# Two-layer mixing trunk with retention, pooling, spatial gating and convolutional FFN

A Trainium2 kernel in Tile, and a series of changes to it. Each change is traced through the code, then its result is given.

The kernel keeps eight [128, 512] residual tiles X in SBUF, features on partitions and tokens along the free dimension, and runs DEPTH = 2 layers of mixing followed by ffn. Weights stream through W: the sync queue loads a raw slot, the scalar engine rounds it to an F32R hi part, the vector engine forms lo, and mm3 sums three matmul products per slice in PSUM. Norm feeds scaled copies of X forward and applies the token statistics later, through nm.tok or nm.bc. Working tiles rotate through 45 units of 2 KiB under one tag, eight PSUM banks and small pools, while Tile derives waits from the reads and writes of each tile. Retention heads go through scores, ymix, yvar and ycat; the three branches meet in cat, which oproj adds back to X.

## The inputs

The reference program's inputs, by name, type and shape:

~~~text
x: float32 [1, 512, 1024]
norm1_g: float32 [2, 1024]
w_in: float32 [2, 1024, 2816]
a_vnorm_g: float32 [2, 256]
a_ws: float32 [2, 4, 128, 128]
a_bs: float32 [2, 4, 128]
b_w: float32 [2, 4, 64, 64]
b_scale: float32 [2, 256]
c_norm_g: float32 [2, 512]
w_out: float32 [2, 1024, 1024]
norm2_g: float32 [2, 1024]
w_up: float32 [2, 1024, 5632]
conv_w: float32 [2, 3, 5632]
conv_b: float32 [2, 5632]
w_down: float32 [2, 2816, 1024]
final_g: float32 [1024]
~~~

## The kernel

This version passes the check below.

~~~python
from contextlib import ExitStack
import numpy as np
import concourse.bass as bass
import concourse.tile as tile
from concourse import mybir
from concourse._compat import with_exitstack
from concourse.masks import make_identity
F32 = mybir.dt.float32
F32R = mybir.dt.float32r
AF = mybir.ActivationFunctionType
ALU = mybir.AluOpType
AX = mybir.AxisListType
P = 128
D = 1024
T = 512
DEPTH = 2
KT = D // P
NT = T // P
AW = 256
CW = 512
HEADS = 8
DH = 64
CHUNK = 64
DFF = 2816
FT = DFF // P
NHALF = 2
FH = FT // NHALF
WINS = (2, 4, 8, 16)
EPS = 1e-6
C_N1, C_N2, C_VG, C_BS, C_CG, C_CW, C_CB = 0, 8, 16, 18, 20, 24, 24 + 3 * 2 * FT
LC = C_CB + 2 * FT
C_FG = DEPTH * LC
NV = C_FG + KT
SLOTS_PER_LAYER = 96
LOOK = 3
class Weights:
    def __init__(self, tc, ctx, wflat):
        self.nc = tc.nc
        self.w = wflat
        self.raw_pool = ctx.enter_context(tc.tile_pool(name="wraw", bufs=5))
        self.hi_pool = ctx.enter_context(tc.tile_pool(name="whi", bufs=LOOK + 2))
        self.lo_pool = ctx.enter_context(tc.tile_pool(name="wlo", bufs=LOOK + 2))
        self.n = DEPTH * SLOTS_PER_LAYER
        self.next = 0
        self.slots = {}
    def first(self, load_x):
        nc = self.nc
        for s in range(4):
            raw = self.raw_pool.tile([P, 2, T], F32, tag="raw", name=f"wr{s}")
            hi = self.hi_pool.tile([P, 2, T], F32R, tag="hi", name=f"wh{s}")
            lo = self.lo_pool.tile([P, 2, T], F32R, tag="lo", name=f"wl{s}")
            for i in range(2):
                r = raw[:, i]
                nc.sync.dma_start(out=r, in_=self.w[s, :, i * T : (i + 1) * T])
                load_x(2 * s + i)
                nc.scalar.copy(hi[:, i], r)
                nc.vector.tensor_tensor(out=lo[:, i], in0=r, in1=hi[:, i].bitcast(F32), op=ALU.subtract)
            self.slots[s] = tuple(t.rearrange("p a (b c) -> p (a b) c", c=P) for t in (hi, lo))
        self.next = 4
    def _emit(self, s):
        nc = self.nc
        src = self.raw_pool.tile([P, KT, P], F32, tag="raw", name=f"wr{s}")
        nc.sync.dma_start(out=src, in_=self.w[s].rearrange("p (k c) -> p k c", k=KT))
        hi = self.hi_pool.tile([P, KT, P], F32R, tag="hi", name=f"wh{s}")
        lo = self.lo_pool.tile([P, KT, P], F32R, tag="lo", name=f"wl{s}")
        nc.scalar.copy(hi, src)
        nc.vector.tensor_tensor(out=lo, in0=src, in1=hi.bitcast(F32), op=ALU.subtract)
        self.slots[s] = (hi, lo)
        self.slots.pop(s - LOOK - 2, None)
    def get(self, s):
        while self.next < min(self.n, s + LOOK + 1):
            self._emit(self.next)
            self.next += 1
        return self.slots[s]
@with_exitstack
def trunk(ctx: ExitStack, tc: tile.TileContext, xT, wflat, vec, ws_t, bias_t, bw, rope, dmask, cnt, sel, out):
    nc = tc.nc
    cp = ctx.enter_context(tc.tile_pool(name="const", bufs=1))
    lp = ctx.enter_context(tc.tile_pool(name="layer", bufs=1))
    up = ctx.enter_context(tc.tile_pool(name="units", bufs=45))
    pp = ctx.enter_context(tc.tile_pool(name="padded", bufs=4))
    sp = ctx.enter_context(tc.tile_pool(name="small", bufs=4))
    qsp = ctx.enter_context(tc.tile_pool(name="qs", bufs=4))
    psp = ctx.enter_context(tc.tile_pool(name="ps", bufs=8, space=bass.MemoryType.PSUM))
    W = Weights(tc, ctx, wflat)
    def U(name, dt=F32, cols=T):
        return up.tile([P, cols], dt, tag="u", name=name)
    def PS(name):
        return psp.tile([P, T], F32, tag="ps", name=name)
    def f(ap):
        return ap.bitcast(F32)
    def split(src, name, cols=T):
        hi = U(name + "h", F32R, cols)
        lo = U(name + "l", F32R, cols)
        nc.scalar.copy(hi, src)
        nc.vector.tensor_tensor(out=lo, in0=src, in1=f(hi), op=ALU.subtract)
        return hi, lo
    X = []
    vecs = cp.tile([P, NV], F32, name="vecs")
    ident = cp.tile([P, P], F32, name="ident")
    make_identity(nc, ident)
    ones = cp.tile([P, 1], F32, name="ones")
    nc.vector.memset(ones, 1.0)
    eps = cp.tile([P, 1], F32, name="eps")
    nc.vector.memset(eps, EPS)
    selt = cp.tile([P, 2], F32, name="selt")
    nc.gpsimd.dma_start(out=selt, in_=sel)
    cntt = cp.tile([P, 2, 17], F32, name="cntt")
    nc.gpsimd.dma_start(out=cntt, in_=cnt)
    dmp = ctx.enter_context(tc.tile_pool(name="dm", bufs=3))
    def rsqrt(src, n, scale, name):
        m = sp.tile([P, n], F32, tag="rm", name=name + "m")
        nc.vector.tensor_scalar(out=m, in0=src, scalar1=scale, scalar2=EPS, op0=ALU.mult, op1=ALU.add)
        r0 = sp.tile([P, n], F32, tag="r0", name=name + "a")
        nc.scalar.activation(out=r0, in_=src, func=AF.Sqrt, scale=scale, bias=eps)
        nc.vector.reciprocal(r0, r0)
        nc.vector.tensor_tensor(out=m, in0=m, in1=r0, op=ALU.mult)
        nc.vector.tensor_tensor(out=m, in0=m, in1=r0, op=ALU.mult)
        nc.vector.tensor_scalar(out=m, in0=m, scalar1=-0.5, scalar2=1.5, op0=ALU.mult, op1=ALU.add)
        r = sp.tile([P, n], F32, tag="rr", name=name + "r")
        nc.vector.tensor_tensor(out=r, in0=r0, in1=m, op=ALU.mult)
        return r
    class Norm:
        def __init__(self, name, col):
            self.name, self.col = name, col
            self.h, self.l = [], []
            self.s = None
        def feed(self, k, parts=True):
            n = f"{self.name}_{k}"
            if parts:
                g = vecs[:, self.col + k : self.col + k + 1]
                hi = U(n + "h", F32R)
                lo = U(n + "l", F32R)
                nc.scalar.activation(out=hi, in_=X[k], func=AF.Identity, scale=g)
                nc.vector.scalar_tensor_tensor(out=lo, in0=X[k], scalar=g, in1=f(hi), op0=ALU.mult, op1=ALU.subtract)
                self.h.append(hi)
                self.l.append(lo)
            sq = U(n + "q")
            nc.scalar.activation(out=sq, in_=X[k], func=AF.Square)
            if k == 0:
                self.s = sq
            elif k == KT - 1:
                self.last = sq
            else:
                nc.gpsimd.tensor_tensor(out=self.s, in0=self.s, in1=sq, op=ALU.add)
        def stats(self):
            n = self.name
            ss = PS(n + "ss")
            for b in range(NT):
                bs = slice(b * P, (b + 1) * P)
                nc.tensor.matmul(ss[:, b : b + 1], self.s[:, bs], ones, start=True, stop=False)
                nc.tensor.matmul(ss[:, b : b + 1], self.last[:, bs], ones, start=False, stop=True)
            self.tok = rsqrt(ss[:, :NT], NT, 1.0 / D, n)
        def spread(self, copy=True):
            n = self.name
            rb = PS(n + "rb")
            for b in range(NT):
                nc.tensor.matmul(
                    rb[:, b * P : (b + 1) * P],
                    self.tok[:, b : b + 1].to_broadcast([P, P]),
                    ident,
                    start=True,
                    stop=True,
                )
            self.bc = rb
            if copy:
                self.bc = U(n + "bc")
                nc.scalar.copy(self.bc, rb)
    def mm3(ps, wt, k, xh, xl, first, last):
        hi, lo = wt
        nc.tensor.matmul(ps, hi[:, k, :], xh, start=first, stop=False)
        nc.tensor.matmul(ps, hi[:, k, :], xl, start=False, stop=False)
        nc.tensor.matmul(ps, lo[:, k, :], xh, start=False, stop=last)
    def proj(name, s, hs, ls, order=range(KT)):
        wt = W.get(s)
        ps = PS(name)
        order = list(order)
        for i, k in enumerate(order):
            mm3(ps, wt, k, hs[k], ls[k], i == 0, i == KT - 1)
        return ps
    def token_proj(name, s0, nslots, ncols, hs, ls):
        per = D // ncols
        pack = T // ncols
        full = [PS(f"{name}{b}") for b in range(NT // pack)]
        banks = [full[b // pack][:, (b % pack) * ncols : (b % pack + 1) * ncols] for b in range(NT)]
        for i in range(nslots):
            hi, lo = W.get(s0 + i)
            hi = hi.rearrange("p k c -> p (k c)").rearrange("p (k c) -> p k c", c=ncols)
            lo = lo.rearrange("p k c -> p (k c)").rearrange("p (k c) -> p k c", c=ncols)
            for kk in range(per):
                k = i * per + kk
                for b in range(NT):
                    o = banks[b]
                    bs = slice(b * P, (b + 1) * P)
                    nc.tensor.matmul(o, hs[k][:, bs], hi[:, kk, :], start=k == 0 and b % pack == 0, stop=False)
                    nc.tensor.matmul(o, hs[k][:, bs], lo[:, kk, :], start=False, stop=False)
                    nc.tensor.matmul(o, ls[k][:, bs], hi[:, kk, :], start=False, stop=k == KT - 1 and b % pack == pack - 1)
        return banks
    def mixing(l, nm, nxt):
        base = l * SLOTS_PER_LAYER
        vc = l * LC
        hs, ls = nm.h, nm.l
        def col(c):
            return vecs[:, vc + c : vc + c + 1]
        wst = lp.tile([P, 4, P], F32, tag="wst", name=f"wst{l}")
        nc.gpsimd.dma_start(out=wst, in_=ws_t[l])
        nc.gpsimd.memset(wst[CHUNK:P, :, 0:CHUNK], 0.0)
        bit = lp.tile([P, 2, P], F32, tag="bit", name=f"bit{l}")
        nc.gpsimd.dma_start(out=bit, in_=bias_t[l])
        bwt = lp.tile([P, 2, P], F32, tag="bwt", name=f"bwt{l}")
        nc.gpsimd.dma_start(out=bwt, in_=bw[l])
        cosr, sinr = U(f"cos{l}"), U(f"sin{l}")
        nc.gpsimd.dma_start(out=cosr, in_=rope[0])
        nc.gpsimd.dma_start(out=sinr, in_=rope[1])
        vb = token_proj(f"v{l}_", base, 4, CW, hs, ls)
        nm.stats()
        V = []
        def v_begin():
            for b in range(NT):
                vf = U(f"vf{l}_{b}")
                nc.scalar.activation(out=vf, in_=vb[b], func=AF.Identity, scale=nm.tok[:, b : b + 1])
                V.append(vf)
        def v_center(bs):
            mus = []
            for b in bs:
                mu = sp.tile([P, HEADS], F32, tag="mu", name=f"mu{l}_{b}")
                mus.append(mu)
                nc.vector.reduce_sum(mu, V[b].rearrange("p (h e) -> p h e", h=HEADS), axis=AX.X)
            for b, mu in zip(bs, mus):
                nc.vector.tensor_scalar(out=mu, in0=mu, scalar1=1.0 / DH, scalar2=None, op0=ALU.mult)
            for b, mu in zip(bs, mus):
                v3 = V[b].rearrange("p (h e) -> p h e", h=HEADS)
                nc.vector.tensor_tensor(
                    out=v3, in0=v3, in1=mu.unsqueeze(2).to_broadcast([P, HEADS, DH]), op=ALU.subtract
                )
            for b in bs:
                V[b] = split(V[b], f"V{l}_{b}")
        def rotated(name, ps):
            t, w = U(name + "t"), U(name + "w")
            nc.vector.tensor_tensor(out=t, in0=ps, in1=cosr, op=ALU.mult)
            for i in range(4):
                j = i ^ 1
                nc.scalar.copy(w[32 * i : 32 * i + 32], ps[32 * j : 32 * j + 32])
            nc.vector.tensor_tensor(out=w, in0=w, in1=sinr, op=ALU.mult)
            nc.vector.tensor_tensor(out=t, in0=t, in1=w, op=ALU.add)
            return t
        halves = (slice(0, DH), slice(DH, P))
        QS = {}
        def q(p):
            ps = proj(f"q{l}_{p}", base + 4 + 2 * p, hs, ls)
            if p == 0:
                nm.spread()
                nc.vector.tensor_tensor(out=cosr, in0=cosr, in1=nm.bc, op=ALU.mult)
                nc.vector.tensor_tensor(out=sinr, in0=sinr, in1=nm.bc, op=ALU.mult)
                v_begin()
            t = rotated(f"rq{l}_{p}", ps)
            qs = [qsp.tile([P, 2, T], F32R, tag="qs", name=f"qs{l}_{p}_{o}") for o in range(2)]
            for o in range(2):
                a, b = halves[o], halves[1 - o]
                nc.scalar.copy(qs[o][a, 0], t[a])
                nc.vector.tensor_tensor(out=qs[o][a, 1], in0=t[a], in1=f(qs[o])[a, 0], op=ALU.subtract)
                nc.gpsimd.dma_start(out=f(qs[o])[b], in_=f(qs[o])[a])
            QS[p] = qs
        def k(p):
            qs = QS.pop(p)
            t = rotated(f"rk{l}_{p}", proj(f"k{l}_{p}", base + 5 + 2 * p, hs, ls))
            for o in range(2):
                a, b = halves[o], halves[1 - o]
                ks = U(f"ks{l}_{p}_{o}", F32R)
                nc.scalar.copy(ks[a], t[a])
                nc.vector.tensor_tensor(out=ks[b], in0=t[a], in1=f(ks)[a], op=ALU.subtract)
                stacks[2 * p + o] = qs[o], ks
        stacks = {}
        S = {}
        y_sb = {}
        yn = {}
        def scores(h):
            qs, ks = stacks.pop(h)
            dmt = dmp.tile([P, P + T], F32, tag="dm", name=f"dm{l}_{h}")
            nc.sync.dma_start(out=dmt, in_=dmask[h])
            res = []
            for i, blocks in enumerate((((0, 0, 512, 0),), ((1, 128, 384, 0),), ((3, 256, 256, 0), (2, 256, 256, 256)))):
                ps = PS(f"sc{l}_{h}_{i}")
                n = 0
                for j, t0, w, o in blocks:
                    js = slice(j * P, (j + 1) * P)
                    nc.tensor.matmul(ps[:, o : o + w], ks[:, js], qs[:, 0, t0 : t0 + w], start=True, stop=False)
                    nc.tensor.matmul(ps[:, o : o + w], ks[:, js], qs[:, 1, t0 : t0 + w], start=False, stop=True)
                    n = o + w
                sf = U(f"sf{l}_{h}_{i}", F32, n)
                if i < 2:
                    nc.vector.tensor_tensor(out=sf, in0=ps[:, :n], in1=dmt[:, P : P + n], op=ALU.mult)
                else:
                    nc.vector.tensor_tensor(
                        out=sf.rearrange("p (a t) -> p a t", a=2),
                        in0=ps.rearrange("p (a t) -> p a t", a=2),
                        in1=bass.AP(tensor=dmt.tensor, offset=dmt.offset, ap=[dmt.ap[0], [P, 2], [1, 256]]),
                        op=ALU.mult,
                    )
                res.append(split(sf, f"S{l}_{h}_{i}", n))
            S[h] = res
        def ymix(h):
            s = S.pop(h)
            ps = PS(f"y{l}_{h}")
            todo = ((0, 0, 0, 512, 0), (1, 1, 128, 384, 0), (2, 2, 256, 256, 256), (3, 2, 256, 256, 0))
            cs = slice(h * DH, (h + 1) * DH)
            for j, i, t0, w, o in todo:
                sh, sl = s[i]
                vh, vl = V[j]
                dst = ps[:DH, t0 : t0 + w]
                nc.tensor.matmul(dst, vh[:, cs], sh[:, o : o + w], start=j == 0, stop=False)
                nc.tensor.matmul(dst, vh[:, cs], sl[:, o : o + w], start=False, stop=False)
                nc.tensor.matmul(dst, vl[:, cs], sh[:, o : o + w], start=False, stop=j == 3)
            p, odd = divmod(h, 2)
            if not odd:
                y_sb[p] = U(f"ysb{l}_{p}")
            nc.scalar.copy(y_sb[p][odd * DH : odd * DH + DH], ps[:DH])
            if odd:
                ysq[p] = U(f"ysq{l}_{p}")
                nc.scalar.activation(out=ysq[p], in_=y_sb[p], func=AF.Square)
        ysq = {}
        yr = {}
        def yvar(p):
            sq = ysq.pop(p)
            vps = PS(f"yv{l}_{p}")
            for b in range(NT):
                nc.tensor.matmul(vps[:, 2 * b : 2 * b + 2], sq[:, b * P : (b + 1) * P], selt, start=True, stop=True)
            yr[p] = rsqrt(vps[:, : 2 * NT], 2 * NT, 1.0 / DH, f"yr{l}_{p}")
        def ycat(p):
            r = yr.pop(p)
            rb = PS(f"yb{l}_{p}")
            for b in range(NT):
                for o in range(2):
                    nc.tensor.matmul(
                        rb[o * DH : o * DH + DH, b * P : (b + 1) * P],
                        r[:, 2 * b + o : 2 * b + o + 1].to_broadcast([P, DH]),
                        ident,
                        start=True,
                        stop=True,
                    )
            y = y_sb.pop(p)
            nc.vector.scalar_tensor_tensor(out=y, in0=y, scalar=col(C_CG + p), in1=rb, op0=ALU.mult, op1=ALU.mult)
            g = yn.pop(p)
            nc.vector.tensor_tensor(out=g, in0=g, in1=y, op=ALU.mult)
            cat[4 + p] = split(g, f"c{l}_{4 + p}")
        cat = [None] * KT
        def gate(p):
            ps = proj(f"g{l}_{p}", base + 12 + p, hs, ls)
            g = U(f"gs{l}_{p}")
            nc.vector.tensor_tensor(out=g, in0=ps, in1=nm.bc, op=ALU.mult)
            nc.scalar.activation(out=g, in_=g, func=AF.Silu)
            yn[p] = g
        def pool(i):
            ps = proj(f"xb{l}_{i}", base + 18 + i, hs, ls)
            PAD = 16
            def padded(n):
                t = pp.tile([P, PAD + T], F32, tag="pad", name=f"{n}{l}_{i}")
                nc.gpsimd.memset(t[:, :PAD], 0.0)
                return t
            xb = padded("xbp")
            nc.vector.tensor_tensor(out=xb[:, PAD:], in0=ps, in1=nm.bc, op=ALU.mult)
            pooled = U(f"pl{l}_{i}")
            prev, win, g = xb, 1, 0
            while g < 2:
                cur = padded(f"s{win}_")
                lo = 0 if g == 0 else DH
                nc.vector.tensor_tensor(
                    out=cur[lo:P, PAD:], in0=prev[lo:P, PAD:], in1=prev[lo:P, PAD - win : PAD + T - win], op=ALU.add
                )
                win *= 2
                if win == WINS[2 * i + g]:
                    r = slice(g * DH, (g + 1) * DH)
                    nc.vector.scalar_tensor_tensor(
                        out=pooled[r], in0=cur[r, PAD:], scalar=cntt[r, i, 16:17], in1=xb[r, PAD:],
                        op0=ALU.mult, op1=ALU.subtract,
                    )
                    e = sp.tile([P, 16], F32, tag="edge", name=f"edge{l}_{i}{g}")
                    nc.vector.tensor_tensor(out=e[r], in0=cur[r, PAD : PAD + 16], in1=cntt[r, i, :16], op=ALU.mult)
                    nc.vector.tensor_tensor(out=pooled[r, :16], in0=e[r], in1=xb[r, PAD : PAD + 16], op=ALU.subtract)
                    g += 1
                prev = cur
            return pooled
        def poolmap(i, pooled):
            mp = PS(f"bm{l}_{i}")
            nc.tensor.matmul(mp, bwt[:, i, :], pooled, start=True, stop=True)
            yb = U(f"yb{l}_{i}")
            nc.scalar.activation(out=yb, in_=mp, func=AF.Identity, scale=col(C_BS + i))
            cat[2 + i] = split(yb, f"c{l}_{2 + i}")
        def va_begin():
            ab = token_proj(f"va{l}_", base + 16, 2, AW, hs, ls)
            sv = sp.tile([P, NT], F32, tag="sv", name=f"sv{l}")
            va = []
            for b in range(NT):
                v = U(f"va{l}_{b}", F32, AW)
                nc.scalar.activation(out=v, in_=ab[b], func=AF.Gelu_apprx_tanh, scale=nm.tok[:, b : b + 1])
                junk = U(f"vj{l}_{b}", F32, AW)
                nc.scalar.activation(out=junk, in_=v, func=AF.Square, accum_out=sv[:, b : b + 1])
                va.append(v)
            rv = rsqrt(sv, NT, 1.0 / AW, f"rv{l}")
            for b in range(NT):
                nc.vector.tensor_scalar(out=va[b], in0=va[b], scalar1=rv[:, b : b + 1], scalar2=None, op0=ALU.mult)
            return va
        def spatial(va):
            gp = [PS(f"sg{l}_{i}") for i in range(2)]
            for b in range(NT):
                for h in range(4):
                    nc.tensor.matmul(
                        gp[h // 2][(h % 2) * DH : (h % 2) * DH + DH, b * P : (b + 1) * P],
                        va[b][:, h * DH : (h + 1) * DH],
                        wst[:, h, :],
                        start=True,
                        stop=True,
                    )
            res = []
            for i in range(2):
                o = U(f"sgo{l}_{i}")
                nc.vector.scalar_tensor_tensor(
                    out=o.rearrange("p (b t) -> p b t", b=NT),
                    in0=gp[i].rearrange("p (b t) -> p b t", b=NT),
                    scalar=col(C_VG + i),
                    in1=bit[:, i, :].unsqueeze(1).to_broadcast([P, NT, P]),
                    op0=ALU.mult,
                    op1=ALU.add,
                )
                res.append(o)
            return res
        def acat(i, o):
            ps = proj(f"u{l}_{i}", base + 20 + i, hs, ls)
            u = U(f"us{l}_{i}")
            nc.vector.tensor_tensor(out=u, in0=ps, in1=nm.bc, op=ALU.mult)
            nc.scalar.activation(out=u, in_=u, func=AF.Gelu_apprx_tanh)
            nc.vector.tensor_tensor(out=u, in0=u, in1=o, op=ALU.mult)
            cat[i] = split(u, f"c{l}_{i}")
        q(0)
        k(0)
        v_center((0, 1))
        q(1)
        v_center((2, 3))
        k(1)
        scores(0)
        q(2)
        scores(1)
        k(2)
        ymix(0)
        scores(2)
        q(3)
        ymix(1)
        scores(3)
        k(3)
        ymix(2)
        scores(4)
        gate(0)
        ymix(3)
        scores(5)
        gate(1)
        yvar(0)
        ymix(4)
        scores(6)
        gate(2)
        ycat(0)
        ymix(5)
        scores(7)
        gate(3)
        yvar(1)
        ymix(6)
        va = va_begin()
        ycat(1)
        ymix(7)
        p0 = pool(0)
        yvar(2)
        p1 = pool(1)
        ycat(2)
        yvar(3)
        sg = spatial(va)
        acat(0, sg[0])
        poolmap(0, p0)
        ycat(3)
        acat(1, sg[1])
        poolmap(1, p1)
        ch, cl = [c[0] for c in cat], [c[1] for c in cat]
        order = (4, 5, 6, 2, 7, 0, 3, 1)
        banks = {}
        def oproj(m, a, b):
            if m not in banks:
                banks[m] = PS(f"o{l}_{m}")
            wt = W.get(base + 22 + m)
            for i in range(a, b):
                k = order[i]
                mm3(banks[m], wt, k, ch[k], cl[k], i == 0, i == KT - 1)
        oproj(0, 0, KT - 2)
        oproj(1, 0, KT - 2)
        for m in range(KT):
            oproj(m, KT - 2 if m < 2 else 0, KT)
            ps = banks[m]
            nc.vector.tensor_tensor(out=X[m], in0=X[m], in1=ps, op=ALU.add)
            nxt.feed(m)
    def ffn(l, nm, nxt, parts):
        base = l * SLOTS_PER_LAYER + 30
        vc = l * LC
        hs, ls = nm.h, nm.l
        s = base
        up_ps = [proj(f"up{l}_0_0", s, hs, ls)]
        nm.stats()
        up_ps.append(proj(f"up{l}_0_1", s + 1, hs, ls))
        nm.spread()
        for hf in range(NHALF):
            G = []
            for j in range(hf * FH, hf * FH + FH):
                c2 = []
                for which in range(2):
                    n = f"{l}_{j}_{which}"
                    ps = up_ps.pop(0) if up_ps else proj("up" + n, s, hs, ls)
                    s += 1
                    t = which * FT + j
                    w = [vecs[:, vc + C_CW + i * 2 * FT + t : vc + C_CW + i * 2 * FT + t + 1] for i in range(3)]
                    u = U("uu" + n)
                    nc.vector.tensor_tensor(out=u, in0=ps, in1=nm.bc, op=ALU.mult)
                    c = U("cc" + n)
                    nc.scalar.activation(
                        out=c, in_=u, func=AF.Identity, scale=w[2], bias=vecs[:, vc + C_CB + t : vc + C_CB + t + 1]
                    )
                    for d in (1, 2):
                        nc.vector.scalar_tensor_tensor(
                            out=c[:, d:], in0=u[:, : T - d], scalar=w[2 - d], in1=c[:, d:], op0=ALU.mult, op1=ALU.add
                        )
                    if which == 0:
                        nc.scalar.activation(out=c, in_=c, func=AF.Silu)
                    c2.append(c)
                nc.vector.tensor_tensor(out=c2[0], in0=c2[0], in1=c2[1], op=ALU.mult)
                G.append(split(c2[0], f"G{l}_{j}"))
            if hf == NHALF - 1:
                warm = sp.tile([P, 1], F32, tag="warm", name=f"warm{l}")
                nc.scalar.activation(out=warm, in_=eps, func=AF.Sqrt)
            for m in range(KT):
                ps = PS(f"dn{l}_{hf}_{m}")
                for k in range(FH):
                    i = m * FH + k
                    mm3(ps, W.get(s + i // KT), i % KT, G[k][0], G[k][1], k == 0, k == FH - 1)
                nc.vector.tensor_tensor(out=X[m], in0=X[m], in1=ps, op=ALU.add)
                if hf == NHALF - 1:
                    nxt.feed(m, parts)
            s += FH
    nm = Norm("n1_0", C_N1)
    nc.scalar.dma_start(out=vecs, in_=vec)
    def load_x(k):
        xt = cp.tile([P, T], F32, name=f"x{k}")
        nc.sync.dma_start(out=xt, in_=xT[k])
        X.append(xt)
        nm.feed(k)
    W.first(load_x)
    for l in range(DEPTH):
        n2 = Norm(f"n2_{l}", l * LC + C_N2)
        mixing(l, nm, n2)
        last = l == DEPTH - 1
        nm = Norm(f"n1_{l + 1}", C_FG if last else (l + 1) * LC + C_N1)
        ffn(l, n2, nm, not last)
    xg = []
    for k in range(2):
        xg.append(U(f"xg{k}"))
        nc.scalar.activation(out=xg[k], in_=X[k], func=AF.Identity, scale=vecs[:, C_FG + k : C_FG + k + 1])
    nm.stats()
    nm.spread(copy=False)
    rb = nm.bc
    bc = U("fbc")
    nc.scalar.copy(bc, rb)
    for k in reversed(range(KT)):
        o = U(f"fin{k}")
        if k < 2:
            nc.gpsimd.tensor_tensor(out=o, in0=xg[k], in1=bc, op=ALU.mult)
        else:
            nc.vector.scalar_tensor_tensor(
                out=o, in0=X[k], scalar=vecs[:, C_FG + k : C_FG + k + 1], in1=rb, op0=ALU.mult, op1=ALU.mult
            )
        nc.sync.dma_start(out=out[k], in_=o)
def _tables():
    f = np.float32
    half = DH // 2
    inv = f(10000.0) ** (-np.arange(half, dtype=f) / f(half))
    ang = (np.arange(T, dtype=f)[:, None] * inv[None, :]).astype(f)
    c, s = np.cos(ang).T, np.sin(ang).T
    rope = np.stack([np.tile(c, (4, 1)), np.tile(np.concatenate([-s, s]), (2, 1))]).astype(f)
    lg = np.log1p(-np.exp2(-5.0 - np.arange(HEADS, dtype=np.float64)))
    s = np.arange(P)[:, None]
    t = np.arange(T)[None, :]
    ok = (s // CHUNK) <= (t // CHUNK)
    dm = np.where(ok[None], np.exp(lg[:, None, None] * np.abs(t - s)[None]) * DH**-0.5, 0.0)
    dmask = np.concatenate([np.zeros((HEADS, P, P)), dm], axis=2).astype(f)
    cnt = np.zeros((P, 2, 17), f)
    for i in range(2):
        for p in range(P):
            w = WINS[2 * i + p // DH]
            cnt[p, i, :16] = 1.0 / np.minimum(np.arange(16) + 1, w)
            cnt[p, i, 16] = 1.0 / w
    sel = np.zeros((P, 2), f)
    sel[:DH, 0] = 1.0
    sel[DH:, 1] = 1.0
    return rope, dmask, cnt, sel
def _pack_weights(w_in, w_out, w_up, w_down):
    slots = []
    def cols(w, idx):
        n = len(idx)
        return w[:, idx].reshape(-1, P, n).transpose(1, 0, 2)
    r = np.arange
    for l in range(DEPTH):
        w = w_in[l]
        v = cols(w, 1792 + r(CW))
        slots += [v[:, 2 * i : 2 * i + 2].reshape(P, D) for i in range(4)]
        for p in range(4):
            slots += [cols(w, b + p * P + r(P)).reshape(P, D) for b in (768, 1280)]
        slots += [cols(w, 2304 + p * P + r(P)).reshape(P, D) for p in range(4)]
        va = cols(w, AW + r(AW))
        slots += [va[:, 4 * i : 4 * i + 4].reshape(P, D) for i in range(2)]
        slots += [cols(w, 512 + p * P + r(P)).reshape(P, D) for p in range(2)]
        slots += [cols(w, p * P + r(P)).reshape(P, D) for p in range(2)]
        slots += [cols(w_out[l], m * P + r(P)).reshape(P, D) for m in range(KT)]
        for hf in range(NHALF):
            for j in range(hf * FH, hf * FH + FH):
                slots += [cols(w_up[l], which * DFF + j * P + r(P)).reshape(P, D) for which in range(2)]
            d = w_down[l][hf * FH * P : (hf + 1) * FH * P]
            d = d.reshape(FH, P, KT, P).transpose(1, 2, 0, 3).reshape(P, FH, D)
            slots += [d[:, i] for i in range(FH)]
    return np.stack(slots)
def kernel(**inputs):
    import concourse.bacc as _bacc
    from concourse.bass_utils import run_bass_kernel_spmd as _run
    a = {k: np.asarray(v) for k, v in inputs.items()}
    def c(v):
        return v.reshape(-1, P).T
    vec = []
    for l in range(DEPTH):
        vec += [c(a["norm1_g"][l]), c(a["norm2_g"][l]), c(a["a_vnorm_g"][l]), c(a["b_scale"][l]), c(a["c_norm_g"][l])]
        vec += [c(a["conv_w"][l, i]) for i in range(3)] + [c(a["conv_b"][l])]
    vec.append(c(a["final_g"]))
    rope, dmask, cnt, sel = _tables()
    bias_t = np.repeat(a["a_bs"].reshape(DEPTH, 2, 2, 1, P), DH, axis=3).reshape(DEPTH, 2, P, P).transpose(0, 2, 1, 3)
    bw = np.zeros((DEPTH, P, 2, P), a["b_w"].dtype)
    for g in range(4):
        o = (g % 2) * DH
        bw[:, o : o + DH, g // 2, o : o + DH] = a["b_w"][:, g]
    arrays = {
        "xT": a["x"][0].T.reshape(KT, P, T),
        "wflat": _pack_weights(a["w_in"], a["w_out"], a["w_up"], a["w_down"]),
        "vec": np.concatenate(vec, axis=1),
        "ws_t": a["a_ws"].transpose(0, 3, 1, 2),
        "bias_t": bias_t,
        "bw": bw,
        "rope": rope,
        "dmask": dmask,
        "cnt": cnt,
        "sel": sel,
    }
    nc = _bacc.Bacc("TRN2", target_bir_lowering=False, num_devices=1)
    feed, args = {}, []
    for name, v in arrays.items():
        v = np.ascontiguousarray(v)
        feed[f"in_{name}_dram"] = v
        args.append(nc.dram_tensor(f"in_{name}_dram", v.shape, mybir.dt.from_np(v.dtype), kind="ExternalInput").ap())
    args.append(nc.dram_tensor("out_0_dram", (KT, P, T), F32, kind="ExternalOutput").ap())
    with tile.TileContext(nc) as tc:
        trunk(tc, *args)
    r = _run(nc, [feed], core_ids=[0])
    y = r.results[0]["out_0_dram"]
    return np.ascontiguousarray(y.reshape(D, T).T)[None]
~~~

## The check

Each version is built for the chip and then run in the instruction-level simulator with its race detector on. The run must end, and the outputs must be finite and agree with the reference within bounds. A version can fail by a data race (a PSUM bank conflict among them), a semaphore race, a deadlock, NaN or inf, wrong values, a read of memory that it has not written, or a refusal by the build. The simulator fills memory that was never written with NaN and refuses most reads of bytes that still belong to an earlier tile. Tile gives a tile its slot at its first write; tiles of one tag take their slots in the order in which the code first writes them, while other ready work may be reordered; a deadlock over slots is found when the kernel is built.

## Change 1, to the kernel above

~~~diff
--- before.py
+++ after.py
@@ -142,7 +142,7 @@
             elif k == KT - 1:
                 self.last = sq
             else:
-                nc.gpsimd.tensor_tensor(out=self.s, in0=self.s, in1=sq, op=ALU.add)
+                nc.vector.tensor_tensor(out=self.s, in0=self.s, in1=sq, op=ALU.add)
         def stats(self):
             n = self.name
             ss = PS(n + "ss")
@@ -247,7 +247,7 @@
         halves = (slice(0, DH), slice(DH, P))
         QS = {}
         def q(p):
-            ps = proj(f"q{l}_{p}", base + 4 + 2 * p, hs, ls)
+            ps = proj(f"q{l}_{p}", base + 4 + 3 * p, hs, ls)
             if p == 0:
                 nm.spread()
                 nc.vector.tensor_tensor(out=cosr, in0=cosr, in1=nm.bc, op=ALU.mult)
@@ -263,7 +263,7 @@
             QS[p] = qs
         def k(p):
             qs = QS.pop(p)
-            t = rotated(f"rk{l}_{p}", proj(f"k{l}_{p}", base + 5 + 2 * p, hs, ls))
+            t = rotated(f"rk{l}_{p}", proj(f"k{l}_{p}", base + 5 + 3 * p, hs, ls))
             for o in range(2):
                 a, b = halves[o], halves[1 - o]
                 ks = U(f"ks{l}_{p}_{o}", F32R)
@@ -345,7 +345,7 @@
             cat[4 + p] = split(g, f"c{l}_{4 + p}")
         cat = [None] * KT
         def gate(p):
-            ps = proj(f"g{l}_{p}", base + 12 + p, hs, ls)
+            ps = proj(f"g{l}_{p}", base + 6 + 3 * p, hs, ls)
             g = U(f"gs{l}_{p}")
             nc.vector.tensor_tensor(out=g, in0=ps, in1=nm.bc, op=ALU.mult)
             nc.scalar.activation(out=g, in_=g, func=AF.Silu)
@@ -360,25 +360,23 @@
             xb = padded("xbp")
             nc.vector.tensor_tensor(out=xb[:, PAD:], in0=ps, in1=nm.bc, op=ALU.mult)
             pooled = U(f"pl{l}_{i}")
-            prev, win, g = xb, 1, 0
-            while g < 2:
-                cur = padded(f"s{win}_")
-                lo = 0 if g == 0 else DH
-                nc.vector.tensor_tensor(
-                    out=cur[lo:P, PAD:], in0=prev[lo:P, PAD:], in1=prev[lo:P, PAD - win : PAD + T - win], op=ALU.add
-                )
-                win *= 2
-                if win == WINS[2 * i + g]:
-                    r = slice(g * DH, (g + 1) * DH)
+            cur, win = xb, 1
+            while win < WINS[2 * i + 1]:
+                nxt_s = padded(f"s{win}_")
+                a, b = cur[:, PAD:], cur[:, PAD - win : PAD + T - win]
+                if 2 * win < WINS[2 * i + 1]:
+                    nc.vector.tensor_tensor(out=nxt_s[:, PAD:], in0=a, in1=b, op=ALU.add)
+                else:
                     nc.vector.scalar_tensor_tensor(
-                        out=pooled[r], in0=cur[r, PAD:], scalar=cntt[r, i, 16:17], in1=xb[r, PAD:],
-                        op0=ALU.mult, op1=ALU.subtract,
+                        out=nxt_s[:, PAD:], in0=b, scalar=selt[:, 1:2], in1=a, op0=ALU.mult, op1=ALU.add
                     )
-                    e = sp.tile([P, 16], F32, tag="edge", name=f"edge{l}_{i}{g}")
-                    nc.vector.tensor_tensor(out=e[r], in0=cur[r, PAD : PAD + 16], in1=cntt[r, i, :16], op=ALU.mult)
-                    nc.vector.tensor_tensor(out=pooled[r, :16], in0=e[r], in1=xb[r, PAD : PAD + 16], op=ALU.subtract)
-                    g += 1
-                prev = cur
+                cur, win = nxt_s, 2 * win
+            nc.vector.scalar_tensor_tensor(
+                out=pooled, in0=cur[:, PAD:], scalar=cntt[:, i, 16:17], in1=xb[:, PAD:], op0=ALU.mult, op1=ALU.subtract
+            )
+            edge = sp.tile([P, 16], F32, tag="edge", name=f"edge{l}_{i}")
+            nc.vector.tensor_tensor(out=edge, in0=cur[:, PAD : PAD + 16], in1=cntt[:, i, :16], op=ALU.mult)
+            nc.vector.tensor_tensor(out=pooled[:, :16], in0=edge, in1=xb[:, PAD : PAD + 16], op=ALU.subtract)
             return pooled
         def poolmap(i, pooled):
             mp = PS(f"bm{l}_{i}")
@@ -433,52 +431,52 @@
             cat[i] = split(u, f"c{l}_{i}")
         q(0)
         k(0)
+        gate(0)
         v_center((0, 1))
         q(1)
+        scores(0)
         v_center((2, 3))
         k(1)
-        scores(0)
+        scores(1)
+        gate(1)
+        ymix(0)
         q(2)
-        scores(1)
+        scores(2)
+        ymix(1)
         k(2)
-        ymix(0)
-        scores(2)
+        scores(3)
+        gate(2)
+        yvar(0)
+        ymix(2)
         q(3)
-        ymix(1)
-        scores(3)
+        scores(4)
+        ymix(3)
+        ycat(0)
         k(3)
-        ymix(2)
-        scores(4)
-        gate(0)
-        ymix(3)
         scores(5)
-        gate(1)
-        yvar(0)
-        ymix(4)
-        scores(6)
-        gate(2)
-        ycat(0)
-        ymix(5)
-        scores(7)
         gate(3)
         yvar(1)
+        ymix(4)
+        va = va_begin()
+        scores(6)
+        ymix(5)
+        ycat(1)
+        p0 = pool(0)
+        scores(7)
         ymix(6)
-        va = va_begin()
-        ycat(1)
-        ymix(7)
-        p0 = pool(0)
         yvar(2)
         p1 = pool(1)
+        ymix(7)
         ycat(2)
-        yvar(3)
         sg = spatial(va)
         acat(0, sg[0])
         poolmap(0, p0)
-        ycat(3)
+        yvar(3)
         acat(1, sg[1])
         poolmap(1, p1)
+        ycat(3)
         ch, cl = [c[0] for c in cat], [c[1] for c in cat]
-        order = (4, 5, 6, 2, 7, 0, 3, 1)
+        order = (4, 5, 6, 2, 0, 1, 3, 7)
         banks = {}
         def oproj(m, a, b):
             if m not in banks:
@@ -606,8 +604,7 @@
         v = cols(w, 1792 + r(CW))
         slots += [v[:, 2 * i : 2 * i + 2].reshape(P, D) for i in range(4)]
         for p in range(4):
-            slots += [cols(w, b + p * P + r(P)).reshape(P, D) for b in (768, 1280)]
-        slots += [cols(w, 2304 + p * P + r(P)).reshape(P, D) for p in range(4)]
+            slots += [cols(w, b + p * P + r(P)).reshape(P, D) for b in (768, 1280, 2304)]
         va = cols(w, AW + r(AW))
         slots += [va[:, 4 * i : 4 * i + 4].reshape(P, D) for i in range(2)]
         slots += [cols(w, 512 + p * P + r(P)).reshape(P, D) for p in range(2)]
~~~

The change interleaves the gate weights with q and k, reorders the calls in mixing and the order of oproj, moves the square sum to the vector engine, and rewrites pool to work on all partitions at once. Two things are to be checked: whether the selt-weighted last doubling leaves each half of cur with its own window sum, and whether up's 45 slots suffice for the tiles live under the new call order.

`sel[DH:, 1] = 1.0` makes column 1 of selt 0 on partitions 0–63 and 1 on 64–127. For i = 0 the plain add gives window 2 everywhere, then `in0=b, scalar=selt[:, 1:2]` keeps 2 below and makes 4 above. For i = 1 the adds give 2, 4 and 8, and the last step leaves 8 below and 16 above. These are WINS[2 * i] and WINS[2 * i + 1], the windows in cntt. b reaches at most 8 columns back into 16 zeroed ones.

The tightest point is scores(7). Ahead of it stand 16 hs and ls, nm.bc, 8 V, one ks, two yn, one y_sb, 4 for cat[4] and cat[5], 4 va, 6 of S[6], one ysq and pooled: 45.

The matmuls of scores(7) fill three ps banks and finish ks; those of ymix(6) take a fourth of eight, need no new unit, and free S[6]. With 38 left, scores(7) peaks at four finished tiles plus sf, hi and lo: 45. In scores(3) to scores(6) the following ymix likewise frees the preceding head's six.

Verdict: it passes the check.

Result: the version passed the check.

## Change 2, to the kernel above

~~~diff
--- before.py
+++ after.py
@@ -37,21 +37,24 @@
     def __init__(self, tc, ctx, wflat):
         self.nc = tc.nc
         self.w = wflat
-        self.raw_pool = ctx.enter_context(tc.tile_pool(name="wraw", bufs=5))
+        self.raw_pool = ctx.enter_context(tc.tile_pool(name="wraw", bufs=3))
         self.hi_pool = ctx.enter_context(tc.tile_pool(name="whi", bufs=LOOK + 2))
         self.lo_pool = ctx.enter_context(tc.tile_pool(name="wlo", bufs=LOOK + 2))
         self.n = DEPTH * SLOTS_PER_LAYER
         self.next = 0
         self.slots = {}
+        self.raw = None
     def first(self, load_x):
         nc = self.nc
         for s in range(4):
-            raw = self.raw_pool.tile([P, 2, T], F32, tag="raw", name=f"wr{s}")
+            if s % 2 == 0:
+                raw = self.raw_pool.tile([P, 2, 2, T], F32, tag="raw", name=f"wr{s}")
             hi = self.hi_pool.tile([P, 2, T], F32R, tag="hi", name=f"wh{s}")
             lo = self.lo_pool.tile([P, 2, T], F32R, tag="lo", name=f"wl{s}")
             for i in range(2):
-                r = raw[:, i]
-                nc.sync.dma_start(out=r, in_=self.w[s, :, i * T : (i + 1) * T])
+                r = raw[:, s % 2, i]
+                c = (s % 2) * 2 + i
+                nc.sync.dma_start(out=r, in_=self.w[s // 2][:, c * T : (c + 1) * T])
                 load_x(2 * s + i)
                 nc.scalar.copy(hi[:, i], r)
                 nc.vector.tensor_tensor(out=lo[:, i], in0=r, in1=hi[:, i].bitcast(F32), op=ALU.subtract)
@@ -59,8 +62,10 @@
         self.next = 4
     def _emit(self, s):
         nc = self.nc
-        src = self.raw_pool.tile([P, KT, P], F32, tag="raw", name=f"wr{s}")
-        nc.sync.dma_start(out=src, in_=self.w[s].rearrange("p (k c) -> p k c", k=KT))
+        if s % 2 == 0:
+            self.raw = self.raw_pool.tile([P, 2, KT, P], F32, tag="raw", name=f"wr{s}")
+            nc.sync.dma_start(out=self.raw, in_=self.w[s // 2].rearrange("p (a k c) -> p a k c", a=2, k=KT))
+        src = self.raw[:, s % 2]
         hi = self.hi_pool.tile([P, KT, P], F32R, tag="hi", name=f"wh{s}")
         lo = self.lo_pool.tile([P, KT, P], F32R, tag="lo", name=f"wl{s}")
         nc.scalar.copy(hi, src)
@@ -77,7 +82,7 @@
     nc = tc.nc
     cp = ctx.enter_context(tc.tile_pool(name="const", bufs=1))
     lp = ctx.enter_context(tc.tile_pool(name="layer", bufs=1))
-    up = ctx.enter_context(tc.tile_pool(name="units", bufs=45))
+    up = ctx.enter_context(tc.tile_pool(name="units", bufs=46))
     pp = ctx.enter_context(tc.tile_pool(name="padded", bufs=4))
     sp = ctx.enter_context(tc.tile_pool(name="small", bufs=4))
     qsp = ctx.enter_context(tc.tile_pool(name="qs", bufs=4))
@@ -107,7 +112,8 @@
     nc.gpsimd.dma_start(out=selt, in_=sel)
     cntt = cp.tile([P, 2, 17], F32, name="cntt")
     nc.gpsimd.dma_start(out=cntt, in_=cnt)
-    dmp = ctx.enter_context(tc.tile_pool(name="dm", bufs=3))
+    dmt = cp.tile([P, HEADS, P + T], F32, name="dmt")
+    nc.gpsimd.dma_start(out=dmt, in_=dmask)
     def rsqrt(src, n, scale, name):
         m = sp.tile([P, n], F32, tag="rm", name=name + "m")
         nc.vector.tensor_scalar(out=m, in0=src, scalar1=scale, scalar2=EPS, op0=ALU.mult, op1=ALU.add)
@@ -276,8 +282,6 @@
         yn = {}
         def scores(h):
             qs, ks = stacks.pop(h)
-            dmt = dmp.tile([P, P + T], F32, tag="dm", name=f"dm{l}_{h}")
-            nc.sync.dma_start(out=dmt, in_=dmask[h])
             res = []
             for i, blocks in enumerate((((0, 0, 512, 0),), ((1, 128, 384, 0),), ((3, 256, 256, 0), (2, 256, 256, 256)))):
                 ps = PS(f"sc{l}_{h}_{i}")
@@ -289,12 +293,12 @@
                     n = o + w
                 sf = U(f"sf{l}_{h}_{i}", F32, n)
                 if i < 2:
-                    nc.vector.tensor_tensor(out=sf, in0=ps[:, :n], in1=dmt[:, P : P + n], op=ALU.mult)
+                    nc.vector.tensor_tensor(out=sf, in0=ps[:, :n], in1=dmt[:, h, P : P + n], op=ALU.mult)
                 else:
                     nc.vector.tensor_tensor(
                         out=sf.rearrange("p (a t) -> p a t", a=2),
                         in0=ps.rearrange("p (a t) -> p a t", a=2),
-                        in1=bass.AP(tensor=dmt.tensor, offset=dmt.offset, ap=[dmt.ap[0], [P, 2], [1, 256]]),
+                        in1=bass.AP(tensor=dmt.tensor, offset=dmt[:, h].offset, ap=[dmt.ap[0], [P, 2], [1, 256]]),
                         op=ALU.mult,
                     )
                 res.append(split(sf, f"S{l}_{h}_{i}", n))
@@ -584,7 +588,7 @@
     t = np.arange(T)[None, :]
     ok = (s // CHUNK) <= (t // CHUNK)
     dm = np.where(ok[None], np.exp(lg[:, None, None] * np.abs(t - s)[None]) * DH**-0.5, 0.0)
-    dmask = np.concatenate([np.zeros((HEADS, P, P)), dm], axis=2).astype(f)
+    dmask = np.concatenate([np.zeros((HEADS, P, P)), dm], axis=2).astype(f).transpose(1, 0, 2)
     cnt = np.zeros((P, 2, 17), f)
     for i in range(2):
         for p in range(P):
@@ -619,7 +623,8 @@
             d = w_down[l][hf * FH * P : (hf + 1) * FH * P]
             d = d.reshape(FH, P, KT, P).transpose(1, 2, 0, 3).reshape(P, FH, D)
             slots += [d[:, i] for i in range(FH)]
-    return np.stack(slots)
+    a = np.stack(slots)
+    return np.ascontiguousarray(a.reshape(-1, 2, P, D).transpose(0, 2, 1, 3).reshape(-1, P, 2 * D))
 def kernel(**inputs):
     import concourse.bacc as _bacc
     from concourse.bass_utils import run_bass_kernel_spmd as _run
~~~

The change loads weight slots in pairs through three double-size raw buffers, raises up to 46 buffers, and replaces the per-head mask loads by one resident dmt. Two things are to be checked: whether all pools together fit the usable SBUF of a partition, and whether each half of w[s // 2] that first and _emit convert holds the weights of slot s.

Per partition, const holds eight X tiles of 2 KiB, about 2.3 KiB of small tiles and `dmt` at 8 × 640 × 4 bytes = 20 KiB: 38.3 KiB. Then come layer 4, units 46 × 2 = 92, padded 8.25, small 1 and qs 16 KiB, together 159.6. The raw pool takes three tiles of [P, 2, KT, P], 3 × 8 = 24 KiB, and whi 5 × 4 = 20 KiB, which makes 203.6.

The Trainium skill's SBUF page gives 224 KiB active, of which 16 KiB is descriptor scratch, so about 208 KiB is usable. Under 4.5 KiB remains when the last pool, `self.lo_pool`, asks for its five F32R tiles of 4 KiB, 20 KiB. The sum of 223.6 KiB cannot be placed.

The halves themselves are right. `transpose(0, 2, 1, 3)` puts slot s at columns (s % 2) * D of w[s // 2]; first reads column block (s % 2) * 2 + i, and _emit starts at the even slot 4 and converts `self.raw[:, s % 2]`. The kernel fails on space before any weight is loaded.

Verdict: the build refuses it.

Result: the version was refused by the build.

~~~text
ValueError: Not enough space for pool "wlo" with 20 kb per partition, max_allocated=0 in MemoryType.SB. There was 4.25 kb per partition left
  Pool allocated at kernel.py:42
  line 665, in kernel: trunk(tc, *args)
~~~

## Change 3, to the kernel above

~~~diff
--- before.py
+++ after.py
@@ -294,7 +294,7 @@
                     nc.vector.tensor_tensor(
                         out=sf.rearrange("p (a t) -> p a t", a=2),
                         in0=ps.rearrange("p (a t) -> p a t", a=2),
-                        in1=bass.AP(tensor=dmt.tensor, offset=dmt.offset, ap=[dmt.ap[0], [P, 2], [1, 256]]),
+                        in1=bass.AP(tensor=dmt.tensor, offset=dmt[:, h].offset, ap=[dmt.ap[0], [P, 2], [1, 256]]),
                         op=ALU.mult,
                     )
                 res.append(split(sf, f"S{l}_{h}_{i}", n))
~~~

The change takes the start of the hand-built mask pattern for the third score block from dmt[:, h] and no longer from dmt. Two things are to be checked: whether the pattern starts at the first column of head h's mask for every h, and whether its two runs of 256 columns stay inside the columns of dmt that the load wrote.

Here `dmt = dmp.tile([P, P + T], F32, tag="dm"` has two dimensions and already holds the mask of one head, since `in_=dmask[h]` loaded it. Columns 0–127 are zeros and column 128 is the first of dm. In this tile `dmt[:, h]` selects column h, so its offset lies h elements past the start. The pattern starts correctly only for h = 0; seven of eight heads read their mask h columns late.

The runs cover columns h to h + 255 and 128 + h to 383 + h. The furthest, for h = 7, is 390 of 640, all loaded, so no unwritten byte is read and the damage is in the values alone.

In the first run key block 3 meets token t at column t - 256 + h. Tokens 384 - h to 383 should meet zeros; they now meet columns from 128 on, whose rows 0–63 are nonzero, and attend to keys 384–447 of a later chunk. In the second run key block 2 gets the decay of token t + h. ymix sums both into tokens 256–511, so the output is wrong there.

Verdict: it gives wrong values.

Result: the version gave wrong values.

~~~text
output 0 (1, 512, 1024): relative error 6.632e-02 (under 2e-2 is asked for); farthest at (0, 383, 525): -1.3074480295181274 for 0.43912166357040405
~~~

## Change 4, on top of change 1

~~~diff
--- before.py
+++ after.py
@@ -37,12 +37,13 @@
     def __init__(self, tc, ctx, wflat):
         self.nc = tc.nc
         self.w = wflat
-        self.raw_pool = ctx.enter_context(tc.tile_pool(name="wraw", bufs=5))
+        self.raw_pool = ctx.enter_context(tc.tile_pool(name="wraw", bufs=3))
         self.hi_pool = ctx.enter_context(tc.tile_pool(name="whi", bufs=LOOK + 2))
         self.lo_pool = ctx.enter_context(tc.tile_pool(name="wlo", bufs=LOOK + 2))
         self.n = DEPTH * SLOTS_PER_LAYER
         self.next = 0
         self.slots = {}
+        self.raw = None
     def first(self, load_x):
         nc = self.nc
         for s in range(4):
@@ -110,15 +111,14 @@
     dmp = ctx.enter_context(tc.tile_pool(name="dm", bufs=3))
     def rsqrt(src, n, scale, name):
         m = sp.tile([P, n], F32, tag="rm", name=name + "m")
-        nc.vector.tensor_scalar(out=m, in0=src, scalar1=scale, scalar2=EPS, op0=ALU.mult, op1=ALU.add)
+        nc.vector.tensor_scalar(out=m, in0=src, scalar1=-0.5 * scale, scalar2=-0.5 * EPS, op0=ALU.mult, op1=ALU.add)
         r0 = sp.tile([P, n], F32, tag="r0", name=name + "a")
         nc.scalar.activation(out=r0, in_=src, func=AF.Sqrt, scale=scale, bias=eps)
         nc.vector.reciprocal(r0, r0)
         nc.vector.tensor_tensor(out=m, in0=m, in1=r0, op=ALU.mult)
         nc.vector.tensor_tensor(out=m, in0=m, in1=r0, op=ALU.mult)
-        nc.vector.tensor_scalar(out=m, in0=m, scalar1=-0.5, scalar2=1.5, op0=ALU.mult, op1=ALU.add)
         r = sp.tile([P, n], F32, tag="rr", name=name + "r")
-        nc.vector.tensor_tensor(out=r, in0=r0, in1=m, op=ALU.mult)
+        nc.vector.scalar_tensor_tensor(out=r, in0=m, scalar=1.5, in1=r0, op0=ALU.add, op1=ALU.mult)
         return r
     class Norm:
         def __init__(self, name, col):
~~~

The change cuts raw_pool to three buffers, adds an attribute self.raw, and folds the constants of rsqrt's Newton step so that one scalar_tensor_tensor finishes it. Two things are to be checked: whether the refolded m and r equal the earlier refinement for every caller's scale, and whether each raw tile's release by its hi and lo conversions never waits on a later load.

Both constants of the first `tensor_scalar` now carry -0.5, so m = -0.5 * (scale * src + EPS). Two multiplications by r0 bring in r0 squared. `scalar=1.5` under ALU.add, then ALU.mult with r0, gives r0 * (1.5 - 0.5 * (scale * src + EPS) * r0 * r0), the step of the version it starts from. scale is only a factor, so 1 / D, 1 / DH and 1 / AW are served alike, and r0 still comes from Sqrt with the full scale and eps.

In first, wr3 takes wr0's buffer; the four conversions of wr0 use fresh hi and lo buffers and two loads issued before wr3's.

Afterwards get(s) emits slot s + 3 into the buffer of raw s. Only the conversions emitted with raw s read that buffer. They need its own load and, from s = 5 on, the hi and lo buffers of slot s - 5, whose matmuls all stand before get(s - 3); oproj's return to base + 22 also precedes get(base + 24). The projection of slot s needs the same conversions. No release therefore waits on a later load.

Verdict: it passes the check.

Result: the version passed the check.

## Change 5, to the kernel above

~~~diff
--- before.py
+++ after.py
@@ -37,12 +37,13 @@
     def __init__(self, tc, ctx, wflat):
         self.nc = tc.nc
         self.w = wflat
-        self.raw_pool = ctx.enter_context(tc.tile_pool(name="wraw", bufs=5))
+        self.raw_pool = ctx.enter_context(tc.tile_pool(name="wraw", bufs=3))
         self.hi_pool = ctx.enter_context(tc.tile_pool(name="whi", bufs=LOOK + 2))
         self.lo_pool = ctx.enter_context(tc.tile_pool(name="wlo", bufs=LOOK + 2))
         self.n = DEPTH * SLOTS_PER_LAYER
         self.next = 0
         self.slots = {}
+        self.raw = None
     def first(self, load_x):
         nc = self.nc
         for s in range(4):
~~~

The change cuts raw_pool from five buffers to three and adds an attribute self.raw set to None. Two things are to be checked: whether the fourth raw tile in first can get a slot from conversions that depend on no later load, and whether a raw load from _emit that waits for a slot on the sync queue never blocks a dmask load its release depends on.

On the sync queue first issues each raw half followed by one X load, so wr3's first half is the thirteenth load. It takes the buffer of wr0, which two copies and two subtracts read. Those write wh0 and wl0, the first of five hi and five lo buffers, and need sync loads one and three. The feed(0) and feed(1) work in front of the copies needs x0 and x1, loads two and four, and vecs from the scalar queue. The fourth tile's slot therefore depends on earlier loads alone.

Later, get(s) emits slot s + 3 into the buffer of raw s. From s = 5 on, its two conversions were emitted in get(s - 3) and write the hi and lo buffers of slot s - 5, whose matmuls stand before that call; the earlier ones write fresh buffers. In q(2), for example, base + 11 waits for base + 8, whose conversions reuse buffers last read in token_proj, ahead of every scores call of that layer.

Any dmask load that such matmuls need stands earlier in the code than the raw load. Only ready work is moved forward, and a load without its slot is not ready, so the raw load cannot hold back that dmask load.

Verdict: it passes the check.

Result: the version passed the check.
